# A change to a kernel

A Trainium2 kernel in Tile. Each change is traced through the code before it is run; then its result is given, and at the end why.

## The inputs

From the reference program:

~~~python
D_MODEL = 2048
BATCH = 1
SEQ = 256
DEPTH = 1
N_FOX_HEADS = 8
FOX_HEAD_DIM = D_MODEL // 16
FOX_WIDTH = N_FOX_HEADS * FOX_HEAD_DIM
N_MLSTM_HEADS = 4
MLSTM_V_DIM = D_MODEL // 8
MLSTM_QK_DIM = MLSTM_V_DIM // 2
MLSTM_WIDTH = N_MLSTM_HEADS * MLSTM_V_DIM
MLSTM_QK_WIDTH = N_MLSTM_HEADS * MLSTM_QK_DIM
MIX_WIDTH = FOX_WIDTH + MLSTM_WIDTH
CONV_WIDTH = 4
D_FF = ((8 * D_MODEL // 3 + 255) // 256) * 256
Q_BLOCK = 128
MLSTM_CHUNK = 64
N_ADA = 9
ALPHA = (2 * DEPTH) ** 0.25
BETA = (8 * DEPTH) ** -0.25
LN_EPS = 1e-5
COL_FOX_Q = 0
COL_FOX_K = COL_FOX_Q + FOX_WIDTH
COL_FOX_V = COL_FOX_K + FOX_WIDTH
COL_FOX_F = COL_FOX_V + FOX_WIDTH
COL_MLSTM_Q = COL_FOX_F + N_FOX_HEADS
COL_MLSTM_K = COL_MLSTM_Q + MLSTM_QK_WIDTH
COL_MLSTM_V = COL_MLSTM_K + MLSTM_QK_WIDTH
COL_MLSTM_I = COL_MLSTM_V + MLSTM_WIDTH
COL_MLSTM_F = COL_MLSTM_I + N_MLSTM_HEADS
COL_MLSTM_O = COL_MLSTM_F + N_MLSTM_HEADS
IN_WIDTH = COL_MLSTM_O + MLSTM_WIDTH
_drawn_inputs = setup_inputs
def setup_inputs(seed: int = 0) -> dict:
    key = jax.random.key(seed)
    ks = jax.random.split(key, 24)
    f32 = jnp.float32
    def nrm(k, shape, s):
        return jax.random.normal(k, shape, f32) * s
    D = D_MODEL
    return {
        'x': nrm(ks[0], (BATCH, SEQ, D), 1.0),
        'c': nrm(ks[1], (BATCH, D), 1.0),
        'w_ada': nrm(ks[2], (DEPTH, D, N_ADA * D), 0.1 * D ** -0.5),
        'b_ada': nrm(ks[3], (DEPTH, N_ADA * D), 0.01),
        'ffn1_w_in': nrm(ks[4], (DEPTH, D, 2 * D_FF), D ** -0.5),
        'ffn1_w_out': nrm(ks[5], (DEPTH, D_FF, D), BETA * D_FF ** -0.5),
        'ln1_g': 1.0 + nrm(ks[6], (DEPTH, D), 0.05),
        'ln1_b': nrm(ks[7], (DEPTH, D), 0.02),
        'w_in': nrm(ks[8], (DEPTH, D, IN_WIDTH), D ** -0.5),
        'fox_f_bias': jnp.linspace(1.0, 6.0, N_FOX_HEADS, dtype=f32)[None, :] + nrm(ks[9], (DEPTH, N_FOX_HEADS), 0.1),
        'mlstm_conv_w': nrm(ks[10], (DEPTH, CONV_WIDTH, 2 * MLSTM_QK_WIDTH), CONV_WIDTH ** -0.5),
        'mlstm_conv_b': nrm(ks[11], (DEPTH, 2 * MLSTM_QK_WIDTH), 0.02),
        'mlstm_i_bias': nrm(ks[12], (DEPTH, N_MLSTM_HEADS), 0.1),
        'mlstm_f_bias': jnp.linspace(3.0, 6.0, N_MLSTM_HEADS, dtype=f32)[None, :] + nrm(ks[13], (DEPTH, N_MLSTM_HEADS), 0.1),
        'mlstm_norm_g': 1.0 + nrm(ks[14], (DEPTH, MLSTM_WIDTH), 0.05),
        'w_out': nrm(ks[15], (DEPTH, MIX_WIDTH, D), BETA * MIX_WIDTH ** -0.5),
        'ln2_g': 1.0 + nrm(ks[16], (DEPTH, D), 0.05),
        'ln2_b': nrm(ks[17], (DEPTH, D), 0.02),
        'ffn2_w_in': nrm(ks[18], (DEPTH, D, 2 * D_FF), D ** -0.5),
        'ffn2_w_out': nrm(ks[19], (DEPTH, D_FF, D), BETA * D_FF ** -0.5),
        'ln3_g': 1.0 + nrm(ks[20], (DEPTH, D), 0.05),
        'ln3_b': nrm(ks[21], (DEPTH, D), 0.02),
    }
def setup_inputs(seed=0):
    import zlib
    import numpy as np
    out = dict(_drawn_inputs(seed))
    spreads = {}
    factors = {'b_ada': 5.098,
     'mlstm_conv_b': 7.331,
     'mlstm_i_bias': 200.0,
     'mlstm_norm_g': 6.076,
     'ln2_b': 2.802,
     'ln3_b': 2.772}
    for name, (base, spread) in spreads.items():
        noise = np.random.default_rng([zlib.crc32(name.encode()), seed]).standard_normal(out[name].shape)
        drawn = base * np.exp(spread * noise) if base else spread * noise
        out[name] = __import__('jax').numpy.asarray(drawn.astype(out[name].dtype))
    for name, factor in factors.items():
        out[name] = (out[name] * factor).astype(out[name].dtype)
    return out
~~~

## The kernel

This version passes the check below. Parts that the changes do not touch are left out, as marked.

~~~python
from contextlib import ExitStack
import concourse.bass as bass
import concourse.tile as tile
from concourse import mybir
from concourse._compat import with_exitstack
F32 = mybir.dt.float32
F32R = mybir.dt.float32r
AF = mybir.ActivationFunctionType
ALU = mybir.AluOpType
AX = mybir.AxisListType
PSUM = bass.MemoryType.PSUM
P = 128
T = 256
D = 2048
KD = D // P
DFF = 5632
KF = DFF // P
ALPHA = 2.0 ** 0.25
EPS = 1e-5
NFH = 8
NMH = 4
MV = 256
C_FQ, C_FK, C_FV = 0, 1024, 2048
C_MQ, C_MK, C_MV, C_MO = 3080, 3592, 4104, 5136
QK_SCALE = 128.0 ** -0.5
NEG = -1.0e30
class Rows:
    def __init__(self, sizes, tile_of):
        self.parts = []
        for i, n in enumerate(sizes):
            first = sum(sizes[:i])
            self.parts.append((first, first + n, tile_of(i, n)))
    def __getitem__(self, key):
        p, k, t = key
        a, b = (k.start, k.stop) if isinstance(k, slice) else (k, k + 1)
        first, tile_ = next((f, x) for f, e, x in self.parts if f <= a and b <= e)
        return tile_[p, slice(a - first, b - first) if isinstance(k, slice) else k - first, t]
@with_exitstack
def layer_kernel(
# ... lines 40 to 45 left out
):
    nc = tc.nc
    V, S, G_, PE, SP = nc.vector, nc.scalar, nc.gpsimd, nc.tensor, nc.sync
    cst = ctx.enter_context(tc.tile_pool(name="cst", bufs=1))
    wp = ctx.enter_context(tc.tile_pool(name="wp", bufs=1))
    def gap(pool, nbytes, name):
        pool.tile([P, nbytes // 4], F32, tag=name, name=name)
    wp.tile([P, 4, 520], F32, tag="raw", bufs=3, name="raw_place")
    gap(wp, 320, "gap_hi")
    wp.tile([P, 1024], F32R, tag="hi", bufs=6, name="hi_place")
    wp.tile([P, 10], F32, tag="sums", bufs=4, name="sums_place")
    wp.tile([P, 2, 3], F32, tag="nm", bufs=4, name="nm_place")
    wp.tile([P, 1024], F32R, tag="lo", bufs=6, name="lo_place")
    ap = ctx.enter_context(tc.tile_pool(name="ap", bufs=1))
    sm = ctx.enter_context(tc.tile_pool(name="sm", bufs=2))
    pm = ctx.enter_context(tc.tile_pool(name="pm", bufs=5, space=PSUM))
    pa = ctx.enter_context(tc.tile_pool(name="pa", bufs=3, space=PSUM))
    def mm_tile(name):
        return pm.tile([P, 512], F32, tag="mm", name=name)
    def aux_tile(name):
        return pa.tile([P, 512], F32, tag="aux", name=name)
    ident = cst.tile([P, P], F32, name="ident")
# ... lines 68 to 70 left out
    tri = ap.tile([P, 2 * P], F32, tag="ahi", name="tri")
# ... lines 72 to 74 left out
    trir = cst.tile([P, 2 * P], F32R, name="trir")
# ... lines 76 to 78 left out
    crow = ap.tile([KD, P], F32, tag="alo", name="crow")
    SP.dma_start(crow, c[0].rearrange("(k p) -> k p", p=P))
    res = cst.tile([P, 2, D], F32, name="res")
    for a in range(2):
        SP.dma_start(res[:, a, :], x[0, a * P:(a + 1) * P, :])
    csil = cst.tile([P, KD], F32, name="csil")
    cps = aux_tile("cps")
    PE.transpose(cps[:, :KD], crow, ident[:KD, :KD])
    S.activation(csil, cps[:, :KD], AF.Silu)
    bcol = cst.tile([P, 9, KD], F32, name="bcol")
    mhalf = cst.tile([P, 8], F32, name="mhalf")
    G_.memset(mhalf, -0.5)
    def load_bcol():
        brow = ap.tile([72, 2, P], F32, tag="ahi", name="brow")
        SP.dma_start(brow, b_ada[0].rearrange("(h r p) -> r h p", h=2, p=P))
        bps = aux_tile("bps")
        for i in range(2):
            PE.transpose(bps[:, i * 72:(i + 1) * 72], brow[:, i, :], ident[:72, :72])
        V.tensor_copy(bcol.rearrange("p v k -> p (v k)"), bps[:, :144])
        for v in (1, 4, 7):
            V.tensor_scalar_add(bcol[:, v, :], bcol[:, v, :], 1.0)
    gbias = cst.tile([P, 16], F32, name="gbias")
    hcol = cst.tile([P, 8, 6], F32, name="hcol")
    def load_mixer_smalls():
        hrow = ap.tile([6, 1024], F32, tag="acc", name="hrow")
# ... lines 104 to 114 left out
    def split(src, hi, lo):
        S.copy(hi, src)
        V.tensor_tensor(out=lo, in0=src, in1=hi.bitcast(F32), op=ALU.subtract)
    scsh = cst.tile([P, 9, KD], F32, name="scsh")
    gate = cst.tile([P, D], F32, name="gate")
    def pair_cols(v, j):
        return w_ada[0, :, v * D:(v + 2) * D].rearrange("k (v n) -> k v n", v=2)[:, :, j * 512:(j + 1) * 512]
    def ada_acc(acc, raw, k):
        if k == 0:
            V.tensor_scalar_mul(acc, raw, csil[:, k:k + 1])
        else:
            V.scalar_tensor_tensor(out=acc, in0=raw, scalar=csil[:, k:k + 1], in1=acc,
                                   op0=ALU.mult, op1=ALU.add)
    def ada_split(acc, tag):
        ahi = ap.tile([P, 512], F32R, tag="ahi", name=f"ahi{tag}")
        alo = ap.tile([P, 512], F32R, tag="alo", name=f"alo{tag}")
        split(acc, ahi, alo)
        return ahi, alo
    def ada_sum(parts, tag):
        bc = aux_tile(f"bc{tag}")
        for i in range(2):
            PE.matmul(bc, onesr, parts[i], start=i == 0, stop=i == 1)
        return bc
    def ada_pair(v, js):
        for j in js:
            src = pair_cols(v, j)
            acc = ap.tile([P, 2, 512], F32, tag="acc", name=f"acc{v}_{j}")
            for k in range(KD):
                raw = ap.tile([P, 2, 512], F32, tag="araw", bufs=2, name=f"ar{v}_{j}_{k}")
                SP.dma_start(raw, src[k * P:(k + 1) * P])
                ada_acc(acc, raw, k)
                yield
            for i in range(2):
                parts = ada_split(acc[:, i, :], f"{v}_{j}_{i}")
                for _ in range(2):
                    yield PAUSE
                bc = ada_sum(parts, f"{v}_{j}_{i}")
                dg = ap.tile([P, 4, P], F32, tag="alo", name=f"dg{v}_{j}_{i}")
                V.tensor_tensor(out=dg, in0=bc.rearrange("p (a b) -> p a b", b=P),
                                in1=ident.unsqueeze(1).to_broadcast([P, 4, P]), op=ALU.mult)
                V.tensor_reduce(out=scsh[:, v + i, j * 4:(j + 1) * 4], in_=dg, axis=AX.X, op=ALU.add)
            cs = scsh[:, v:v + 2, j * 4:(j + 1) * 4]
            V.tensor_tensor(out=cs, in0=cs, in1=bcol[:, v:v + 2, j * 4:(j + 1) * 4], op=ALU.add)
    def ada_gate(v, s):
        for j in range(2):
            c0 = v * D + j * 1024
            acc = ap.tile([P, 1024], F32, tag="acc", name=f"acc{v}_{j}")
            for k in range(KD):
                raw = ap.tile([P, 1024], F32, tag="araw", bufs=2, name=f"ar{v}_{j}_{k}")
                SP.dma_start(raw, w_ada[0, k * P:(k + 1) * P, c0:c0 + 1024])
                ada_acc(acc, raw, k)
                yield
            G_.dma_start(gate[:, j * 1024:(j + 1) * 1024], b_ada[0:1, c0:c0 + 1024].to_broadcast([P, 1024]))
            for i in range(2):
                parts = ada_split(acc[:, i * 512:(i + 1) * 512], f"{v}_{j}_{i}")
                for _ in range(2):
                    yield PAUSE
                bc = ada_sum(parts, f"{v}_{j}_{i}")
                gs = gate[:, j * 1024 + i * 512:j * 1024 + (i + 1) * 512]
                V.scalar_tensor_tensor(out=gs, in0=bc, scalar=1.0, in1=gs, op0=ALU.add, op1=ALU.add)
                if s != 1.0:
                    V.tensor_scalar_mul(gs, gs, s)
    ada_left = {}
    PAUSE = 1
    def ada_queue(*parts):
        def gen():
            for p in parts:
                yield from p
                parts_done[0] += 1
                yield PAUSE
        ada_left["g"] = gen()
    parts_done = [0]
    owed = [0]
    def pump(n):
        owed[0] += n
        while owed[0] >= 1:
            if next(ada_left["g"], 0) is PAUSE:
                break
            owed[0] -= 1
    def need(n):
        while parts_done[0] < n and next(ada_left["g"], 0) != 0:
            owed[0] = 0
    def inv_root(dst, vv):
        G_.tensor_tensor(out=dst, in0=vv, in1=mhalf[:, :vv.shape[-1]], op=ALU.pow)
    def together(*gens):
        gens = list(gens)
        while gens:
            gens = [g for g in gens if next(g, 0) is None]
    def row_std(mv, rs, st, tag):
        V.bn_aggr(mv, st)
        yield
        V.tensor_scalar_add(mv[:, 1:2], mv[:, 1:2], EPS)
        yield
        inv_root(rs, mv[:, 1:2])
        yield
    def small(n, tag, name):
        return (wp if tag == "sums" else sm).tile([P, n], F32, tag=tag, bufs=4, name=name)
    def stat_tile(tag):
        return sm.tile([P, 4, 6], F32, tag="st", bufs=6, name=f"st_{tag}")
    seq = [0]
    def ntag():
        seq[0] += 1
        return str(seq[0])
    def modulate_both(v, j, rs, xT):
        xf = npool.tile([P, 4, T], F32, tag="xf", name=f"xf{ntag()}")
        n = xf.rearrange("p k t -> p (k t)").rearrange("p (a n) -> p a n", a=2)
        for a in range(2):
            S.activation(n[:, a, :], res[:, a, j * 512:(j + 1) * 512], AF.Identity, bias=rs[a][:, 1:2],
                         scale=rs[a][:, 0:1])
        yield
        tps = [aux_tile(f"tp{ntag()}") for _ in range(2)]
        for q in range(4):
            for a in range(2):
                PE.transpose(tps[q // 2][:, (2 * (q % 2) + a) * P:(2 * (q % 2) + a + 1) * P],
                             n[:, a, q * P:(q + 1) * P], ident)
        yield
        for q in range(4):
            k = 4 * j + q
            S.activation(xf[:, q, :], tps[q // 2][:, (q % 2) * T:(q % 2 + 1) * T], AF.Identity,
                         bias=scsh[:, v, k:k + 1], scale=scsh[:, v + 1, k:k + 1])
            hi, lo = (x[:, k, :] for x in xT)
            S.copy(hi, xf[:, q, :])
            yield
            V.tensor_tensor(out=lo, in0=xf[:, q, :], in1=hi.bitcast(F32), op=ALU.subtract)
            yield
    def modulate_tile(v, a, k0, nk, rs, xT, xs=None, on_v=False):
        ts_ = slice(a * P, (a + 1) * P)
        n = npool.tile([P, nk * P], F32, tag="n", bufs=2, name=f"n_{ntag()}")
        r = res[:, a, k0 * P:(k0 + nk) * P]
        if on_v:
            V.tensor_scalar(out=n, in0=r, scalar1=rs[:, 0:1], scalar2=rs[:, 1:2], op0=ALU.mult, op1=ALU.add)
        else:
            S.activation(n, r, AF.Identity, bias=rs[:, 1:2], scale=rs[:, 0:1])
        tp = aux_tile(f"tp{ntag()}")
# ... lines 249 to 252 left out
        xf = npool.tile([P, nk, P], F32, tag="xf" if xs is None else "xe", bufs=2 if xs is None else 6,
                        name=f"xf{ntag()}")
        for q in range(nk):
            k = k0 + q
            if q % 2:
                V.tensor_scalar(out=xf[:, q, :], in0=tpv[:, q, :], scalar1=scsh[:, v + 1, k:k + 1],
                                scalar2=scsh[:, v, k:k + 1], op0=ALU.mult, op1=ALU.add)
            else:
                S.activation(xf[:, q, :], tpv[:, q, :], AF.Identity,
                             bias=scsh[:, v, k:k + 1], scale=scsh[:, v + 1, k:k + 1])
            if xs is not None:
                xs[a, k] = xf[:, q, :]
        yield
        hi, lo = (x[:, k0:k0 + nk, ts_] for x in xT)
        S.copy(hi, xf)
        yield V.tensor_tensor(out=lo, in0=xf, in1=hi.bitcast(F32), op=ALU.subtract)
    def new_xT(tag):
        return (xp.tile([P, KD, T], F32R, name=f"xhi_{tag}"), xp.tile([P, KD, T], F32R, name=f"xlo_{tag}"))
    def load_w(src, nk, w, name, place=None):
        raw = wp.tile([P, nk, w], F32, tag="raw", bufs=3, name=f"raw_{name}")
        SP.dma_start(raw, src.rearrange("(k p) n -> p k n", p=P))
        h = nk // 2 if nk * w <= 2048 else nk // 4
        for q in range(nk // h):
            if place:
                for k in range(q * h, q * h + h):
                    hi, lo = place(k)
                    split(raw[:, k, :], hi, lo)
                    yield k, hi, lo
                continue
            hi = wp.tile([P, h, w], F32R, tag="hi", bufs=6, name=f"hi_{name}{q}")
            lo = wp.tile([P, h, w], F32R, tag="lo", bufs=6, name=f"lo_{name}{q}")
            split(raw[:, q * h:(q + 1) * h, :], hi, lo)
            for kk in range(h):
                yield q * h + kk, hi[:, kk, :], lo[:, kk, :]
    def mm3(o, ah, al, bh, bl, start, stop):
        PE.matmul(o, ah, bh, start=start, stop=False)
        PE.matmul(o, ah, bl, start=False, stop=False)
        return PE.matmul(o, al, bh, start=False, stop=stop)
    def cols_form_a(src, c0, outs, xT, name, npump, halves=(0, 1)):
        xhi, xlo = xT
        for kh in halves:
            for k8, hi, lo in load_w(src[kh * 1024:(kh + 1) * 1024, c0:c0 + 256], 8, 256, f"{name}_{kh}"):
                k = kh * 8 + k8
                for f in range(2):
                    fs = slice(f * P, (f + 1) * P)
                    mm3(outs[f], hi[:, fs], lo[:, fs], xhi[:, k, :], xlo[:, k, :],
                        k == 8 * halves[0], k == 8 * halves[-1] + 7)
            npump()
    def ffn_in(w, xT, hT, j0, tag, npump):
        for j in range(j0, DFF // 256):
            ps = [mm_tile(f"gu_{tag}{j}_{f}") for f in range(2)]
            for gu in range(2):
                cols_form_a(w, gu * DFF + j * 256, [p[:, gu * T:(gu + 1) * T] for p in ps], xT,
                            f"{tag}i{j}_{gu}", npump)
            for f in range(2):
                sg = sm.tile([P, T], F32, tag="sg", bufs=2, name=f"sg_{tag}{j}_{f}")
                S.activation(sg, ps[f][:, :T], AF.Silu)
                V.tensor_tensor(out=hT[:, 2 * j + f, :], in0=sg, in1=ps[f][:, T:], op=ALU.mult)
    def out_proj(w, rows, nk, tag, npump, finish, before=None, turn=0, nheld=3, spare=None):
        st = [stat_tile(f"{tag}{a}") for a in range(2)]
        col = 0
        late = []
        def catch_up(n):
            while n and late:
                if next(late[0], 0) == 0:
                    late.pop(0)
                else:
                    n -= 1
        for width in (1024, 512, 512):
            nb, kn = width // 512, 2048 // width
            nu = nk // kn
            ps = {(a, b): mm_tile(f"o_{tag}{col}{a}{b}") for b in range(nb) for a in range(2)}
            lastg = col + width == D
            held, kept, last = [], [], []
            def products(a, args, w=512, k0=turn, k1=(turn - 1) % nk):
                ts_ = slice(a * P, (a + 1) * P)
                for c in range(0, 512, w):
                    for k, hh, hl, hi, lo in args:
                        for b in range(nb):
                            bs = slice(b * 512 + c, b * 512 + c + w)
                            mm = mm3(ps[a, b][:, c:c + w], hh[:, ts_], hl[:, ts_], hi[:, bs], lo[:, bs],
                                     k == k0, k == k1 and c + w == 512)
                return mm
            def last_products(a, w=512):
                if a == 0:
                    last.append(products(a, held, w))
                    return
                args = held[:-kn] + kept + held[-kn:]
                with tc.issue_after(last[0].ins):
                    products(a, args, w, args[0][0] if kept and nu == nheld + 1 else None, args[-1][0])
            def add_up(a, ps=ps, col=col, bs=range(nb), w=512):
                for b in bs:
                    c0 = col + b * 512
                    for c in range(0, 512, w):
                        cs = slice(c0 + c, c0 + c + w)
                        r, p = res[:, a, cs], ps[a, b][:, c:c + w]
                        V.tensor_tensor(out=p, in0=p, in1=gate[:, cs], op=ALU.mult)
                        yield
                        V.scalar_tensor_tensor(out=r, in0=r, scalar=ALPHA, in1=p, op0=ALU.mult, op1=ALU.add)
                        yield
                    V.bn_stats(st[a][:, c0 // 512, :], res[:, a, c0:c0 + 512])
                    yield
            for i in range(nu):
                u = (i + turn // kn) % nu
                hs = []
                if before:
                    before(u * kn)
                keep = spare and lastg and i == nu - nheld - 1
                place, rows_ = spare() if keep else (None, rows)
                for k in range(u * kn, u * kn + kn, 2):
                    hs += rows_(k)
                for kk, hi, lo in load_w(w[u * kn * P:(u + 1) * kn * P, col:col + width], kn, width,
                                         f"{tag}o{col}_{u}", place):
                    arg = (u * kn + kk, *hs[kk], hi, lo)
                    if keep:
                        products(0, [arg])
                        kept.append(arg)
                    elif lastg and i >= nu - nheld or not lastg and i == nu - 1:
                        held.append(arg)
                    else:
                        for a in range(2):
                            products(a, [arg])
                if not lastg and i == nu - 1:
                    late += [add_up(a, bs=(b,)) for b in range(nb) for a in range(2)]
                    products(0, held)
                    catch_up(2)
                    products(1, held)
                else:
                    catch_up(2)
                if not lastg or i < nu - 4:
                    npump()
            if lastg:
                catch_up(99)
                finish(last_products, add_up, st)
            else:
                col += width
    def ln_params(g, b, tag):
        lg = lnp.tile([P, D], F32, tag="lg", name=f"lg_{tag}")
        lb = lnp.tile([P, D], F32, tag="lb", name=f"lb_{tag}")
        SP.dma_start(lg, g.to_broadcast([P, D]))
        SP.dma_start(lb, b.to_broadcast([P, D]))
        return lg, lb
    def ln_affine(a, rs, mv, lgb, sums, sq):
        for h in range(2):
            cs = slice(h * (D // 2), (h + 1) * (D // 2))
            r = res[:, a, cs]
            V.scalar_tensor_tensor(out=r, in0=r, scalar=mv[:, 0:1], in1=lgb[0][:, cs],
                                   op0=ALU.subtract, op1=ALU.mult)
            yield
# ... lines 402 to 428 left out
    def boundary(products, add_up, st, lgb, v, tag, xT, entry, nk):
        mv, rs, sums, mr = ([small(n, t, f"{t}_{tag}{a}") for a in range(2)]
                            for n, t in ((2, "mv"), (1, "rs"), (10, "sums"), (2, "mr")))
        xs = {}
        sq = ap.tile([P, 1024], F32, tag="araw", bufs=2, name=f"sq_{tag}")
        with tc.manual_schedule(engines={mybir.EngineType.DVE}):
            products(0, 256)
            products(1)
            for _ in add_up(0, w=256):
                pass
            together(row_std(mv[0], rs[0], st[0], f"{tag}a0"))
            aff = [ln_affine(a, rs[a], mv[a], lgb, sums[a], sq) for a in range(2)]
            lns = [ln_stats(mr[a], sums[a], f"{tag}m{a}") for a in range(2)]
            for _ in aff[0]:
                pass
            together(lns[0])
            together(lns[0])
            m = [[modulate_tile(v, a, k, 2, mr[a], xT, xs if k < 6 else None, a + k == 0) for k in range(0, 8, 2)]
                 + [modulate_tile(v, a, k, 2, mr[a], xT) for k in range(8, nk, 2)] for a in range(2)]
            m0, m1 = m
            next(m0[0])
            next(m0[1])
            for _ in add_up(1):
                pass
            together(row_std(mv[1], rs[1], st[1], f"{tag}a1"))
            next(m0[0])
# ... lines 455 to 471 left out
            next(m1[2])
            for i in range(3, len(m0)):
                next(m0[i])
                next(m1[i])
# ... lines 476 to 480 left out
                for b in (m0[i], m1[i]):
                    next(entry, None)
                    last = next(b)
        return last, mr, xs
    def to_out(products, add_up, st, lgb):
        mv, rs = ([small(n, t, f"{t}_last{a}") for a in range(2)] for n, t in ((2, "mv"), (1, "rs")))
        with tc.manual_schedule(engines={mybir.EngineType.DVE}):
            products(0, 256)
            products(1, 256)
            def first(a, j):
                r = res[:, a, j * 1024:(j + 1) * 1024]
                V.scalar_tensor_tensor(out=r, in0=r, scalar=mv[a][:, 0:1], in1=lgb[0][:, j * 1024:(j + 1) * 1024],
                                       op0=ALU.subtract, op1=ALU.mult)
            def second(a, c0, c1):
                r = res[:, a, c0:c1]
                V.scalar_tensor_tensor(out=r, in0=r, scalar=rs[a], in1=lgb[1][:, c0:c1], op0=ALU.mult, op1=ALU.add)
                SP.dma_start(out[0, a * P:(a + 1) * P, c0:c1], r)
            for a in range(2):
                for _ in add_up(a, w=256):
                    pass
                together(row_std(mv[a], rs[a], st[a], f"last{a}"))
                for j in range(2):
                    first(a, j)
                if a:
                    second(0, 1536, 2048)
                    second(1, 0, 256)
                    second(1, 256, 512)
                for j in range(a, 3 + a):
                    second(a, j * 512, (j + 1) * 512)
    def cols_1024(raws, xs, split_, load, ps, xT, npump, u0, u1):
        for a in range(2):
            for u, raw in enumerate(raws):
                for q in range(2):
                    k = 2 * u + q
                    for b in range(2):
                        PE.matmul(ps[a, b], xs[a, k], raw(q, b), start=k == 2 * u0, stop=False)
        for u in range(u0 + len(raws), u1):
            for k, hi, lo in split_.get(u) or load(u):
                for a in range(2):
                    ts_ = slice(a * P, (a + 1) * P)
                    for b in range(2):
                        bs = slice(b * 512, (b + 1) * 512)
                        mm3(ps[a, b], xT[0][:, k, ts_], xT[1][:, k, ts_], hi[:, bs], lo[:, bs],
                            k == 2 * u0, k == 2 * u1 - 1)
            npump()
    def entry_of(load, got, u0, u1):
        for u in range(u0, u1):
            got[u] = []
            for item in load(u):
                got[u].append(item)
                yield
    R_F, R_IN, R_OUT, R_MX, R_A, R_B = 1.25, 1.2, 1, 1.42, .9, .6
    NP = 2
    right = dict(side="right")
    def at(rate):
        return lambda: pump(rate)
    hp = tc.alloc_tile_pool(name="hp1", bufs=1)
    hT = Rows([8, 8, 4, KF - 20], lambda i, n: hp.tile([P, n, T], F32, tag=f"hT{i}", name=f"hT1_{i}"))
    h0 = [hp.tile([P, 2, T], F32R, name=f"h0_{i}") for i in range(2)]
    xp = tc.alloc_tile_pool(name="xp1", bufs=1, **right)
    npool = tc.alloc_tile_pool(name="np1", bufs=1, **right)
    xT = new_xT("f1")
    W1 = ffn1_w_in[0]
    def first_ada(j, ws=iter(())):
        src = pair_cols(0, j)
        if j % 2:
            acc = ap.tile([P, 2, 512], F32, tag="acc", name=f"acc0_{j}")
        else:
            acc = gate[:, :1024].rearrange("p (v n) -> p v n", v=2)
        for kk in range(8):
            if kk % 3 == 2:
                raws = []
                for h in range(2):
                    k = 2 * kk + h
                    raw = ap.tile([P, 2, 512], F32, tag="araw", bufs=2, name=f"ar0_{j}_{k}")
                    SP.dma_start(raw, src[k * P:(k + 1) * P])
                    raws.append(raw)
            else:
                raw = wp.tile([P, 2, 2, 512], F32, tag="raw", bufs=3, name=f"ar0_{j}_{kk}")
                for h in range(2):
                    k = 2 * kk + h
                    SP.dma_start(raw[:, h], src[k * P:(k + 1) * P])
                raws = [raw[:, h] for h in range(2)]
            for h in range(2):
                k = 2 * kk + h
                if k < KD - 1:
                    ada_acc(acc, raws[h], k)
                else:
                    for b in range(2):
                        bs = slice(b * 256, (b + 1) * 256)
                        ada_acc(acc[:, :, bs], raws[h][:, :, bs], k)
            if kk == 5:
                mb = modulate_both(0, j, rs0, xT)
            if kk in (5, 6):
                next(mb)
            yield
        cps = aux_tile(f"cp{j}"), mm_tile(f"cq{j}")
        def column(q):
            cp = cps[q % 2][:, q:q + 2]
            for v in range(2):
                PE.matmul(cp[:, v:v + 1], acc[:, v, q * P:(q + 1) * P], ones[:, 0:1], start=True, stop=True)
            k = 4 * j + q
            V.tensor_tensor(out=scsh[:, 0:2, k:k + 1], in0=cp.unsqueeze(2), in1=bcol[:, 0:2, k:k + 1], op=ALU.add)
        column(0)
        next(mb)
        column(1)
        next(mb)
        next(mb)
        column(2)
        next(ws, None)
        next(mb)
        column(3)
        next(mb)
        next(ws, None)
        for _ in mb:
            pass
        yield
    NS = 12
    def first_part(f0, f1):
        if f0 < KF:
            return hT[:, f0:f1, :]
        return gate[:, 1024 + (f0 - KF) * T:1024 + (f1 - KF) * T].rearrange("p (f t) -> p f t", t=T)
    def first_w(j, i):
        c0 = (i % 2) * DFF + i // 2 * 512
        for k, hi, lo in load_w(W1[j * 512:(j + 1) * 512, c0:c0 + 512], 4, 512, f"s{j}_{i}"):
            yield 4 * j + k, hi, lo
    def first_in(j, i, ws):
# ... lines 608 to 610 left out
        for h in range(2):
            for k, hi, lo in ws:
                for b, ps in enumerate(pss):
                    fs = slice((2 * b + h) * P, (2 * b + h + 1) * P)
                    mm3(ps[:, h * T:(h + 1) * T], hi[:, fs], lo[:, fs], xT[0][:, k, :], xT[1][:, k, :],
                        k == 4 * j, k == 4 * j + 3)
        for b, ps in enumerate(pss):
            f0 = 2 * NS * gu + 4 * q + 2 * b
            part = first_part(f0, f0 + 2).rearrange("p f t -> p (f t)")
            if j == 0:
                S.copy(part, ps)
            else:
                V.tensor_tensor(out=part, in0=part, in1=ps, op=ALU.add)
            if j == 3 and gu:
                for f in range(f0, f0 + 2):
                    sg = sm.tile([P, T], F32, tag="sg", bufs=2, name=f"sgs{f}")
# ... lines 627 to 629 left out
    def ws_halves():
        it = first_w(0, 0)
        for _ in range(2):
            ws.extend(next(it) for _ in range(2))
            yield
# ... lines 635 to 653 left out
    for j in range(4):
        fa = first_ada(j + 1) if j < 3 else load_mixer_smalls()
        for i in range(NS):
            first_in(j, i, ws if i + j == 0 else first_w(j, i))
            for _ in range(i not in (4, 9, 11)):
                next(fa, 0)
            if j == 3 and i > 2:
                pump(R_F)
    npool.release()
    ffn_in(W1, xT, hT, NS, "f1", at(R_IN))
    xp.release()
    lnp = tc.alloc_tile_pool(name="ln1", bufs=1, **right)
    lgb = ln_params(ln1_g, ln1_b, "1")
    for t in ("hhi", "hlo"):
        lnp.tile([P, 2, T], F32R, tag=t, bufs=6, name=f"{t}_place")
    gap(lnp, 320, "gap_h")
    need(1)
    W = w_in[0]
    def mo_raw(u):
        raw = wp.tile([P, 2, 1024], F32, tag="raw", bufs=3, name=f"raw_mo{u}")
        SP.dma_start(raw, W[u * 256:(u + 1) * 256, C_MO:C_MO + 1024].rearrange("(k p) n -> p k n", p=P))
        return lambda q, b: raw[:, q, b * 512:(b + 1) * 512]
    def mo_load(u):
        for k, hi, lo in load_w(W[u * 256:(u + 1) * 256, C_MO:C_MO + 1024], 2, 1024, f"mo_{u}"):
            yield 2 * u + k, hi, lo
    ent = {}
    def finish1(products, add_up, st):
        need(2)
        hp.release()
        ent["xp"] = tc.alloc_tile_pool(name="xp2", bufs=1)
        gap(ent["xp"], 544, "gap_x")
        ent["np"] = tc.alloc_tile_pool(name="np2", bufs=1)
        ent["f"] = (products, add_up, st)
    def h_rows(k):
        if first:
            hhi, hlo = first.pop()
        else:
            hhi = lnp.tile([P, 2, T], F32R, tag="hhi", bufs=6, name=f"hh{ntag()}")
            hlo = lnp.tile([P, 2, T], F32R, tag="hlo", bufs=6, name=f"hl{ntag()}")
        split(hT[:, k:k + 2, :], hhi, hlo)
        return [(hhi[:, q, :], hlo[:, q, :]) for q in range(2)]
    first = [h0]
    def spare1():
        ws = [hp.tile([P, 4, 512], F32R, tag=f"hT{i}", name=f"kept{i}") for i in range(2)]
        hs = hp.tile([P, 4, T], F32R, tag="hT2", name="kept2")
        free = [h0, (hs[:, 0:2, :], hs[:, 2:4, :])]
        def rows_(k):
            hi, lo = free.pop(0)
            split(hT[:, k:k + 2, :], hi, lo)
            return [(hi[:, q, :], lo[:, q, :]) for q in range(2)]
        return lambda k: (ws[0][:, k, :], ws[1][:, k, :]), rows_
    out_proj(ffn1_w_out[0], h_rows, KF, "f1", at(R_OUT), finish1, spare=spare1)
    xp, npool = ent["xp"], ent["np"]
    xT = new_xT("mx")
    raws = [mo_raw(u) for u in range(3)]
    mow = {}
    fence, _, xs = boundary(*ent["f"], lgb, 3, "1", xT, entry_of(mo_load, mow, 3, 6), KD)
    lnp.release()
    mps = {(a, b): mm_tile(f"mo{a}{b}") for a in range(2) for b in range(2)}
    with tc.issue_after(fence.ins):
        cols_1024(raws, xs, mow, mo_load, mps, xT, at(R_MX), 0, 8)
    npool.release()
    xhi, xlo = xT
    mx = tc.alloc_tile_pool(name="mx", bufs=1, **right)
    yF = mx.tile([P, NFH, T], F32, tag="yF", name="yF")
    def m_tile(name, dt=F32):
        return mx.tile([P, 2, MV + 2], dt, tag="m", bufs=9, name=name)
    yM = [m_tile(f"yM{h}") for h in range(NMH)]
    og = [m_tile(f"og{h}") for h in range(NMH)]
    mask2 = mx.tile([P, 2 * P], F32, name="mask2")
# ... lines 724 to 728 left out
    def advance(n):
        for g in list(side):
            if n == 0:
                break
            got = next(g, 0)
            if got == 0:
                side.remove(g)
            n -= got is not True
    def until(names):
        while not done.issuperset(names):
            advance(NP)
    def step():
        pump(R_MX)
        advance(NP)
    def wait(names):
        while not done.issuperset(names):
            yield True
    def cols_form_b(c0, col, ws, use, name):
        ps = {(a, b): mm_tile(f"b_{name}{col}{a}{b}") for b in range(len(ws)) for a in range(2)}
        cb = [sum(ws[:b]) for b in range(len(ws) + 1)]
        for u in range(4):
            for k4, hi, lo in load_w(W[u * 512:(u + 1) * 512, c0 + col:c0 + col + cb[-1]], 4, cb[-1],
                                     f"{name}{col}_{u}"):
                k = u * 4 + k4
                for a in range(2):
                    ts_ = slice(a * P, (a + 1) * P)
                    for b in range(len(ws)):
                        bs = slice(cb[b], cb[b + 1])
                        mm3(ps[a, b][:, :ws[b]], xhi[:, k, ts_], xlo[:, k, ts_], hi[:, bs], lo[:, bs],
                            k == 0, k == KD - 1)
            step()
        for b in range(len(ws)):
            for a in range(2):
                use(col + cb[b], a, ps[a, b], ws[b])
    def log_sigmoid(dst, src):
        ab = sm.tile([P, 2, 12], F32, tag="ab", bufs=1, name="ab")
        V.scalar_tensor_tensor(out=ab, in0=src, scalar=-1.0, in1=src, op0=ALU.mult, op1=ALU.max)
        S.activation(ab, ab, AF.Exp, scale=-1.0)
        S.activation(ab, ab, AF.Ln, bias=1.0)
        V.tensor_scalar_min(dst, src, 0.0)
        V.tensor_tensor(out=dst, in0=dst, in1=ab, op=ALU.subtract)
    def cumsum_col(dst, lf, n, tag):
        ps = aux_tile(f"cc_{tag}")
        PE.matmul(ps[:, 0:n], triu1[:, :P], lf[:, 0, :], start=True, stop=True)
        PE.matmul(ps[:, n:2 * n], ones, lf[:, 0, :], start=True, stop=False)
        PE.matmul(ps[:, n:2 * n], triu1[:, :P], lf[:, 1, :], start=False, stop=True)
        V.tensor_copy(dst, ps[:, :2 * n].rearrange("p (a n) -> p a n", a=2))
    def form_a_pair(ca, cb, name):
        ps = [mm_tile(f"pr_{name}{i}") for i in range(2)]
        cols_form_a(W, ca, [p[:, :T] for p in ps], xT, f"{name}a", step)
        cols_form_a(W, cb, [p[:, T:] for p in ps], xT, f"{name}b", step)
        return ps
    gz = mx.tile([P, 2, 16], F32, name="gz")
    def use_fv(col, a, ps, w):
        wv = min(w, 1024 - col)
        S.copy(yF[:, col // P:(col + wv) // P, a * P:(a + 1) * P], ps[:, :wv].rearrange("p (h n) -> p h n", n=P))
        if wv < w:
            V.tensor_tensor(out=gz[:, a, 0:8], in0=ps[:, wv:w], in1=gbias[:, 0:8], op=ALU.add)
    lg = mx.tile([P, 2, 12], F32, name="lg")
    ccol = mx.tile([P, 2, 12], F32, name="ccol")
    fcol, mcol = ccol[:, :, 0:8], ccol[:, :, 8:12]
    nfrow = [mx.tile([8, T], F32R, name=f"nfrow{i}") for i in range(2)]
    rowsel = mx.tile([8, 8], F32R, name="rowsel")
    V.tensor_copy(rowsel, ident[:8, :8])
    def fox_head(qs, h):
        yield from wait(["gates"])
        lps = aux_tile(f"lps{h}")
        s = mx.tile([P, 3 * P], F32, tag="s", bufs=2, name=f"s{h}")
        nm = wp.tile([P, 2, 3], F32, tag="nm", bufs=4, name=f"nm{h}")
# ... lines 798 to 818 left out
        if h in (2, 3):
            pT = mx.tile([P, 2, T + 4], F32, tag="u", bufs=2, name=f"pT{h}").rearrange("p a t -> p (a t)")
        else:
            pT = mx.tile([P, 3 * P], F32, tag="pT", bufs=2, name=f"pT{h}")
# ... lines 823 to 834 left out
    def use_mv(col, a, ps, w):
        wv = min(w, 1024 - col)
        for i in range(0, wv, MV):
            S.copy(yM[(col + i) // MV][:, a, :MV], ps[:, i:i + MV])
        if wv < w:
            V.tensor_tensor(out=gz[:, a, 12:16], in0=ps[:, wv:wv + 4], in1=gbias[:, 8:12], op=ALU.add)
            V.tensor_tensor(out=gz[:, a, 8:12], in0=ps[:, wv + 4:w], in1=gbias[:, 12:16], op=ALU.add)
    acol = mx.tile([P, 2, 4], F32, name="acol")
    nacol = mx.tile([P, 2, 4], F32, name="nacol")
    em = mx.tile([P, 2, 4], F32, name="em")
    ng = [mx.tile([4, T], F32R, name=f"ng{i}") for i in range(2)]
    gp = [mx.tile([4, P + T], F32, name=f"gp{i}") for i in range(2)]
# ... lines 847 to 850 left out
        ps = aux_tile("frow")
# ... lines 852 to 870 left out
        for _ in range(3):
# ... lines 872 to 894 left out
    ss = mx.tile([P, 2, NMH], F32, name="ss")
    def hm(h):
        return yM[h][:, :, :MV]
    def mlstm_head(o, h):
# ... lines 899 to 902 left out
        dm = mx.tile([P, T + P], F32, tag="dm", bufs=2, name=f"dm{h}")
# ... lines 904 to 920 left out
        for tt in range(2):
            dn = sm.tile([P, 2], F32, tag="dn", bufs=4, name=f"dn{h}{tt}")
# ... lines 923 to 930 left out
    rr = mx.tile([P, 8], F32, name="rr")
    def mlstm_rms():
        yield from wait([f"head{h}" for h in range(NMH)])
        V.tensor_scalar(out=ss, in0=ss, scalar1=1.0 / MV, scalar2=EPS, op0=ALU.mult, op1=ALU.add)
        inv_root(rr, ss.rearrange("p a n -> p (a n)"))
        done.add("rms")
        yield
# ... lines 938 to 962 left out
    cols_form_b(C_MV, 512, [256, 264], use_mv, "mv")
    side.append(gates())
    cols_form_b(C_MV, 0, [512], use_mv, "mv")
    def new_qk(name, before):
        until(before)
        return mx.tile([P, 2, T], F32, tag="qk", bufs=4, name=name)
    for j in range(2):
        ps = form_a_pair(C_MQ + j * 256, C_MK + j * 256, f"m{j}")
# ... lines 971 to 973 left out
        for i in range(2):
            u = mx.tile([P, 2, T + 4], F32, tag="u", bufs=2, name=f"u_{j}_{i}")
            V.memset(u[:, :, 0:4], 0.0)
            S.copy(u[:, :, 4:], ps[i].rearrange("p (a t) -> p a t", a=2))
            us.append(u)
            os_.append(new_qk(f"o_{2 * j + i}", ()))
        side.append(conv_heads(us, os_, 2 * j))
        side += [mlstm_head(o, 2 * j + i) for i, o in enumerate(os_)]
    side.append(mlstm_rms())
    side += [mlstm_out(h) for h in range(NMH)]
    for j in (2, 3, 0, 1):
        ps = form_a_pair(C_FQ + j * 256, C_FK + j * 256, f"f{j}")
        for i in range(2):
            h = 2 * j + i
            qs = new_qk(f"qs{h}", [f"o{h - 4}" if h >= 4 else f"qs{h + 4}"])
            S.mul(qs[:, 0, :], ps[i][:, :T], QK_SCALE)
            S.copy(qs[:, 1, :], ps[i][:, T:])
            side.append(fox_head(qs, h))
    cols_form_b(C_FV, 0, [512], use_fv, "fv")
    done.add("fv0")
    xp.release()
    lnp = tc.alloc_tile_pool(name="ln2", bufs=1)
    lgb = ln_params(ln2_g, ln2_b, "2")
    def before(k):
        until([f"row{i}" for i in (k, k + 1)])
        if k == 2:
            need(4)
    gap(lnp, 224, "gap_y")
    yhi, ylo = (lnp.tile([P, NFH, T], F32R, name=f"y{i}") for i in ("hi", "lo"))
    def y_rows(k):
        if k >= 8:
            return [m_parts[(k - 8) // 2, b] for b in range(2)]
        hi, lo = yhi[:, k:k + 2, :], ylo[:, k:k + 2, :]
        if f"parts{k}" not in done:
            split(yF[:, k:k + 2, :], hi, lo)
            done.add(f"parts{k}")
        return [(hi[:, q, :], lo[:, q, :]) for q in range(2)]
    W2 = ffn2_w_in[0]
    def gu_raw(u):
        raw = wp.tile([P, 2, 2, 512], F32, tag="raw", bufs=3, name=f"raw_gu{u}")
        src = W2[u * 256:(u + 1) * 256, :].rearrange("k (g n) -> k g n", g=2)[:, :, :512]
        for k in range(2):
            SP.dma_start(raw[:, k], src[k * P:(k + 1) * P])
        return lambda q, b: raw[:, q, b, :]
    def gu_load(u):
        raw = gu_raw(u)
        for k in range(2):
            hi = wp.tile([P, 1024], F32R, tag="hi", bufs=6, name=f"hi_gu{u}{k}")
            lo = wp.tile([P, 1024], F32R, tag="lo", bufs=6, name=f"lo_gu{u}{k}")
            for b in range(2):
                split(raw(k, b), hi[:, b * 512:(b + 1) * 512], lo[:, b * 512:(b + 1) * 512])
            yield 2 * u + k, hi, lo
    def finish2(products, add_up, st):
        mx.release()
        ent["xp"] = tc.alloc_tile_pool(name="xp3", bufs=1, **right)
        ent["np"] = tc.alloc_tile_pool(name="np3", bufs=1, **right)
        ent["f"] = (products, add_up, st)
    def spare2():
        los = [mx.tile([P, 512], F32R, tag="qk", bufs=4, name=f"lo_kept{k}") for k in range(4)]
        his = mx.tile([P, 4, 512], F32R, tag="yF", name="hi_kept")
        return lambda k: (his[:, k, :], los[k]), y_rows
    out_proj(w_out[0], y_rows, KD, "mx", step, finish2, before, 4, 3, spare2)
    xp, npool = ent["xp"], ent["np"]
    xT = new_xT("f2")
    raws = [gu_raw(u) for u in range(3)]
    guw = {}
    fence, mr2, xs = boundary(*ent["f"], lgb, 6, "2", xT, entry_of(gu_load, guw, 3, 4), 8)
    lnp.release()
    gups = {(a, g): mm_tile(f"ge{g}{a}") for a in range(2) for g in range(2)}
    with tc.issue_after(fence.ins):
        cols_1024(raws, xs, guw, gu_load, gups, xT, at(R_A), 0, 4)
    npool.release()
    hp = tc.alloc_tile_pool(name="hp2", bufs=1)
    hT = hp.tile([P, KF, T], F32, name="hT2")
    first.append([hp.tile([P, 2, T], F32R, name=f"h1_{i}") for i in range(2)])
    npool = tc.alloc_tile_pool(name="np4", bufs=1, **right)
    def part(a, g):
        i = 36 + 4 * a + 2 * g
        return hT[:, i:i + 2, :].rearrange("p f t -> p (f t)")
    for a in range(2):
        for g in range(2):
            S.copy(part(a, g), gups[a, g])
    def half_in(j, kh, tag):
        ps = [mm_tile(f"{tag}{j}_{f}") for f in range(2)]
        for gu in range(2):
            cols_form_a(W2, gu * DFF + j * 256, [p[:, gu * T:(gu + 1) * T] for p in ps], xT,
                        f"{tag}{j}_{gu}", at(R_B if kh else R_A), (kh,))
        return ps
    for j in range(2, 10):
        if j == 8:
            for _ in mb:
                pass
        if j in (7, 9):
            need(5 if j == 7 else 6)
            mb = modulate_both(6, 2 if j == 7 else 3, mr2, xT)
            next(mb)
        ps = half_in(j, 0, "fh")
        for f in range(2):
            i = 2 * j + f
            S.copy(hT[:, i, :], ps[f][:, :T])
            S.copy(hT[:, i + 16, :], ps[f][:, T:])
    for _ in mb:
        pass
    gups = {(a, g): mm_tile(f"gf{g}{a}") for a in range(2) for g in range(2)}
    cols_1024([], {}, {}, gu_load, gups, xT, at(R_B), 4, 8)
    for a in range(2):
        for g in range(2):
            V.tensor_tensor(out=part(a, g), in0=part(a, g), in1=gups[a, g], op=ALU.add)
        S.activation(part(a, 0), part(a, 0), AF.Silu)
        V.tensor_tensor(out=part(a, 0), in0=part(a, 0), in1=part(a, 1), op=ALU.mult)
    for j in range(2, 10):
        ps = half_in(j, 1, "fs")
        if j == 2:
            for a in range(2):
                tp = aux_tile(f"tpe{a}")
                for q in range(4):
                    PE.transpose(tp[:, q * P:(q + 1) * P], part(a, 0)[:, q * P:(q + 1) * P], ident)
                S.copy(hT[:, 0:4, a * P:(a + 1) * P], tp.rearrange("p (k t) -> p k t", k=4))
        for f in range(2):
            i = 2 * j + f
# ... lines 1094 to 1096 left out
            sg = sm.tile([P, T], F32, tag="sg", bufs=2, name=f"sgf{i}")
            S.activation(sg, g, AF.Silu)
            V.tensor_tensor(out=g, in0=sg, in1=u, op=ALU.mult)
    npool.release()
    ffn_in(W2, xT, hT, 10, "f2", at(R_B))
    need(7)
    xp.release()
    lnp = tc.alloc_tile_pool(name="ln3", bufs=1, **right)
    lgb = ln_params(ln3_g, ln3_b, "3")
    for t in ("hhi", "hlo"):
        lnp.tile([P, 2, T], F32R, tag=t, bufs=6, name=f"{t}_place")
    gap(lnp, 320, "gap_h")
    def finish3(products, add_up, st):
        to_out(products, add_up, st, lgb)
    out_proj(ffn2_w_out[0], h_rows, KF, "f2", at(R_B), finish3)
    hp.release()
    lnp.release()
_INS = ['x', 'c', 'w_ada', 'b_ada', 'ffn1_w_in', 'ffn1_w_out', 'ln1_g', 'ln1_b', 'w_in', 'fox_f_bias',
        'mlstm_conv_w', 'mlstm_conv_b', 'mlstm_i_bias', 'mlstm_f_bias', 'mlstm_norm_g', 'w_out',
        'ln2_g', 'ln2_b', 'ffn2_w_in', 'ffn2_w_out', 'ln3_g', 'ln3_b']
_OUTS = [((1, 256, 2048), 'float32')]
def kernel(**inputs):
# ... lines 1119 to 1125 left out
    for name in _INS:
        a = _np.ascontiguousarray(inputs[name])
        arrays[f"in_{name}_dram"] = a
        args.append(nc.dram_tensor(f"in_{name}_dram", a.shape, _mybir.dt.from_np(a.dtype), kind="ExternalInput").ap())
    for i, (shape, dtype) in enumerate(_OUTS):
        dt = _mybir.dt.from_np(_np.dtype(dtype))
        args.append(nc.dram_tensor(f"out_{i}_dram", shape, dt, kind="ExternalOutput").ap())
# ... lines 1133 to 1137 left out
~~~

## The check

Each version is built for the chip and then run in the instruction-level simulator with its race detector on. The run must end, and the outputs must be finite and agree with the reference within bounds. A version can fail by a data race, a semaphore race, a deadlock, NaN or inf, wrong values, a read of memory that it has not written, or a refusal by the build. The simulator fills memory that was never written with NaN and refuses most reads of bytes that still belong to an earlier tile. Tile gives a tile its slot at its first write; tiles of one tag take their slots in the order in which the code first writes them, while other ready work may be reordered; a deadlock over slots is found when the kernel is built. The race detector takes semaphore waits and drains, with what follows from them, as order. Queue order serves between TensorE's matmuls and transposes, except in the row-tile case below; on another engine it does not order a compute instruction's write after an earlier compute instruction's read, whatever the distance. It also counts as data races, when nothing orders them, two engines on one PSUM bank and 32-partition quadrant, reads included; two matmuls from different row tiles of one tiling mode into one bank and quadrant; and two Pool instructions in which different Q7 cores both read or both write the same 16 partitions, the cores being counted from each operand's start partition. A wait on an engine's compute instruction covers its earlier compute instructions. Most reads of SBUF or PSUM bytes last written under another tensor's name are refused, padding included.

## Change 1, to the kernel above

~~~diff
--- before.py
+++ after.py
@@ -142,8 +142,8 @@
             for k in range(KD):
                 raw = ap.tile([P, 2, 512], F32, tag="araw", bufs=2, name=f"ar{v}_{j}_{k}")
                 SP.dma_start(raw, src[k * P:(k + 1) * P])
-                ada_acc(acc, raw, k)
-                yield
+                landing.append((acc, raw, k))
+                yield PAUSE if k == KD - 1 else None
             for i in range(2):
                 parts = ada_split(acc[:, i, :], f"{v}_{j}_{i}")
                 for _ in range(2):
@@ -162,8 +162,8 @@
             for k in range(KD):
                 raw = ap.tile([P, 1024], F32, tag="araw", bufs=2, name=f"ar{v}_{j}_{k}")
                 SP.dma_start(raw, w_ada[0, k * P:(k + 1) * P, c0:c0 + 1024])
-                ada_acc(acc, raw, k)
-                yield
+                landing.append((acc, raw, k))
+                yield PAUSE if k == KD - 1 else None
             G_.dma_start(gate[:, j * 1024:(j + 1) * 1024], b_ada[0:1, c0:c0 + 1024].to_broadcast([P, 1024]))
             for i in range(2):
                 parts = ada_split(acc[:, i * 512:(i + 1) * 512], f"{v}_{j}_{i}")
@@ -185,14 +185,20 @@
         ada_left["g"] = gen()
     parts_done = [0]
     owed = [0]
+    landing = []
+    def add_landed():
+        while landing:
+            ada_acc(*landing.pop(0))
     def pump(n):
+        add_landed()
         owed[0] += n
-        while owed[0] >= 1:
+        while owed[0] >= 1 and len(landing) < 2:
             if next(ada_left["g"], 0) is PAUSE:
                 break
             owed[0] -= 1
     def need(n):
         while parts_done[0] < n and next(ada_left["g"], 0) != 0:
+            add_landed()
             owed[0] = 0
     def inv_root(dst, vv):
         G_.tensor_tensor(out=dst, in0=vv, in1=mhalf[:, :vv.shape[-1]], op=ALU.pow)
@@ -377,8 +383,10 @@
                     products(0, held)
                     catch_up(2)
                     products(1, held)
-                else:
+                elif nu > 4:
                     catch_up(2)
+                elif not lastg:
+                    catch_up(3)
                 if not lastg or i < nu - 4:
                     npump()
             if lastg:
@@ -507,7 +515,7 @@
                     second(1, 256, 512)
                 for j in range(a, 3 + a):
                     second(a, j * 512, (j + 1) * 512)
-    def cols_1024(raws, xs, split_, load, ps, xT, npump, u0, u1):
+    def cols_1024(raws, xs, split_, load, ps, xT, npump, u0, u1, before=None):
         for a in range(2):
             for u, raw in enumerate(raws):
                 for q in range(2):
@@ -515,6 +523,8 @@
                     for b in range(2):
                         PE.matmul(ps[a, b], xs[a, k], raw(q, b), start=k == 2 * u0, stop=False)
         for u in range(u0 + len(raws), u1):
+            if before:
+                before(u)
             for k, hi, lo in split_.get(u) or load(u):
                 for a in range(2):
                     ts_ = slice(a * P, (a + 1) * P)
@@ -1063,19 +1073,26 @@
         if j == 8:
             for _ in mb:
                 pass
-        if j in (7, 9):
-            need(5 if j == 7 else 6)
-            mb = modulate_both(6, 2 if j == 7 else 3, mr2, xT)
+        if j == 7:
+            need(5)
+            mb = modulate_both(6, 2, mr2, xT)
             next(mb)
         ps = half_in(j, 0, "fh")
         for f in range(2):
             i = 2 * j + f
             S.copy(hT[:, i, :], ps[f][:, :T])
             S.copy(hT[:, i + 16, :], ps[f][:, T:])
-    for _ in mb:
-        pass
+    def last_features(u):
+        if u == 5:
+            need(6)
+            mb.append(modulate_both(6, 3, mr2, xT))
+            next(mb[0])
+        if u == 6:
+            for _ in mb[0]:
+                pass
+    mb = []
     gups = {(a, g): mm_tile(f"gf{g}{a}") for a in range(2) for g in range(2)}
-    cols_1024([], {}, {}, gu_load, gups, xT, at(R_B), 4, 8)
+    cols_1024([], {}, {}, gu_load, gups, xT, at(R_B), 4, 8, last_features)
     for a in range(2):
         for g in range(2):
             V.tensor_tensor(out=part(a, g), in0=part(a, g), in1=gups[a, g], op=ALU.add)
~~~

### Trace

1. The diff, hunk by hunk.
 - `ada_pair`: `ada_acc` is replaced by `landing.append(...)`, and the k=15 yield becomes PAUSE. It touches tags `araw` (2 slots) and `acc`.
 - `ada_gate`: the same.
 - `pump`/`need`: `add_landed()` issues the owed accumulations. `pump` flushes first and stops at two entries; `need` flushes after each `next`.
 - `out_proj`: the catch-up count is 2 for nu > 4, 3 for nu = 4 when not last, and none in the last group with nu = 4. It touches PSUM tag `mm`.
 - `cols_1024`: a `before(u)` hook.
 - FFN2: features 12..15 move from j=9 into `last_features`, at u=5 and u=6.

2. FFN2 order. `cols_1024(..., 4, 8, last_features)` reads k=2u, 2u+1. `modulate_both(6, 2, ...)` fills k=8..11 and is drained at j=8, before u=4 and u=5. `modulate_both(6, 3, ...)` fills k=12..15: its first step is at u=5 and it is drained at the head of u=6, ahead of the matmuls on k=12. `half_in(j, 0)` reads only k<8. `mb = []` is set before the call, and the name is free for the closure. `xf` in `np4` has one slot, and its first user is finished at j=8. This closes.

3. Catch-up in `w_out`. Group 0 leaves 4 `add_up` generators of 3 steps, 12 in all. Steps issued: 2 at i=7, then 3+3+3 in group 1, then 2 at its i=3, so 13 of 18. Group 0's four banks are all read before group 2's first matmul is written. Group 1's two banks plus group 2's two make 4 of the 5 `mm` slots. `catch_up(99)` issues the other 5 steps before `finish`. For nu=22 and nu=11 the branch is `catch_up(2)`, as before. This closes.

4. Can a split run before its last accumulation? In `pump`, k=15 yields PAUSE and the next `pump` calls `add_landed()` before resuming. In `need`, `next` comes first, so a `need` entered right at that PAUSE would split too early. That requires `parts_done` still below n at such a point, so the states must be counted. The `ada_queue(...)` call is in left-out lines. The needs fit this order: gate 2 (need 1, before `out_proj`), pair 3 over four j (need 2, before the boundary with v=3), then gate 5 and the pieces of pair 6.

5. Count to `need(1)`. Pumps: i=3..11 gives 9 at 1.25; `ffn_in` j=12..21 gives 10·2·2 = 40 at 1.2. Each chunk takes 16 loads, the last pausing, then four PAUSEs; a part's end adds one more PAUSE.
 - Pumps 1 to 9 load k0..k10, owed .25. Pump 13 loads k14 and k15 (PAUSE), owed 1.05. Pumps 14 to 17 pause, owed 5.85.
 - Pumps 18 to 24 take two loads each (k0..k13), pump 25 takes k14, pump 26 takes k15. Pumps 27 to 30 pause; pump 31 ends part 1, owed 7.65.
 - Pair 3, j=0: pumps 32 to 38 take k0..k13, 39 takes k14 and k15, 40 to 43 pause. j=1: pumps 44 to 49 take k0..k11, owed 2.25.
 So `need(1)` finds `parts_done` = 1 and does nothing.

6. Count to `finish1`. `out_proj` pumps 22 + 11 + 7 (`i < nu - 4` with nu=11) = 40 times at 1.
 - 1: k12, k13. 2: k14, k15. 3 to 6: pauses, owed 5.25.
 - j=2: 7 to 11 take k0..k9, 12 to 16 take k10..k14, 17 takes k15, 18 to 21 pause.
 - j=3: 22 to 26 take k0..k9, 27 to 31 take k10..k14, 32 takes k15, 33 to 36 pause. 37 ends part 2, owed 6.25.
 - Part 3: 38 takes k0, k1; 39 takes k2, k3; 40 takes k4, k5.
 `landing` holds two entries, k4 and k5. `need(2)` sees `parts_done` = 2, its loop does not run, and nothing is flushed.

7. What follows with two entries pending? Both `araw` slots hold k4 and k5, whose only readers are accumulations not yet issued. `boundary` makes `sq = ap.tile([P, 1024], F32, tag="araw", bufs=2, ...)` and hands it to `ln_affine`. The lines that write it are left out, but it is scratch beside `sums`, which feeds `ln_stats` and then `mr`, which `modulate_tile` reads. The first write of `sq` needs an `araw` slot, and so needs `ada_acc` of k4 or k5.

8. Could VectorE run those accumulations early, since other ready work may be reordered? The next flush is the first `npump()` in `cols_1024`, and that call stands inside `with tc.issue_after(fence.ins):`. The fence is `last`, the value of `yield V.tensor_tensor(out=lo, ...)` in `modulate_tile`, so it is a VectorE instruction. Every VectorE instruction traced in that block gets an edge behind it, `ada_acc` included. The fence needs a tile modulated with `mr`, hence the sums, hence `sq`, hence a slot, hence `ada_acc`, which must follow the fence. That is a cycle. Formerly each accumulation was issued beside its load, before `boundary`, so both slots could come free.

9. Robustness of the count. Part 2 ends at `out_proj` pump 37 of 40. If the unseen queue made it end after pump 40, the loop in `need(2)` would flush and `sq` would get its slot. With one pending entry the other slot would do. Owed is 3.25 at pump 40, so two per pump is the steady state there.

10. Remaining needs. With four assumed hidden steps for the second `C_FV` group, 52 pumps at 1.42 finish parts 3 and 4 before `need(4)`. The next five pumps end in the pauses of part 5 with `landing` empty, so `boundary` 2 has its slot. Part 5 is done before `need(5)` and part 6 before `need(6)`. The early split of step 4 is not met on these counts.

11. Weighing. The FFN2 move and the catch-up counts hold. The first fault met is at the first boundary: both `araw` slots are held by accumulations that `issue_after` puts behind an instruction that itself needs a slot for `sq`. If the inferred queue order is right, the cycle holds on every schedule, and the build should report a deadlock over slots. The doubt lies in the unseen queue and the left-out lines of `ln_affine`.

Verdict before the run: it deadlocks (chance of passing: 24 in 100).

### Result

The version deadlocked.

~~~text
DeadlockException: Deadlock detected!
Tile raw_mo_3_8370 (needed by I-8371, InstDMACopy from kernel.py::279) is waiting for a slot of tag 'raw' of pool 'wp' (bufs=3); all of that tag's slots are held by raw_mo0_8107, raw_mo1_8109, raw_mo2_8111.
Tile sq_1_8121 (needed by I-8256, InstActivation from kernel.py::416) is waiting for a slot of tag 'araw' of pool 'ap' (bufs=2); all of that tag's slots are held by ar6_0_4_8010, ar6_0_5_8012.
If the tiles on a line above must be live at the same time, raise bufs= for their tag or give some of them another tag.
  line 1150, in kernel: with _tile.TileContext(nc) as tc:
~~~

## Trying a fix

Steps 6 to 8 hold: `sq_1_8121` waits for `araw`, held by `ar6_0_4_8010` and `ar6_0_5_8012`, k4 and k5, though of pair 6. `boundary` must flush `landing` before `sq`; `need` must flush before resuming, against step 4's early split. The `raw` line follows from that wait.

~~~diff
--- before.py
+++ after.py
@@ -198,4 +198,5 @@
             owed[0] -= 1
     def need(n):
+        add_landed()
         while parts_done[0] < n and next(ada_left["g"], 0) != 0:
             add_landed()
@@ -439,4 +440,5 @@
                             for n, t in ((2, "mv"), (1, "rs"), (10, "sums"), (2, "mr")))
         xs = {}
+        add_landed()
         sq = ap.tile([P, 1024], F32, tag="araw", bufs=2, name=f"sq_{tag}")
         with tc.manual_schedule(engines={mybir.EngineType.DVE}):
~~~

Both pending accumulations are now traced before either boundary and outside `issue_after`, so they need only their loads and both `araw` slots can come free for `sq`. No tile or byte is added. The remaining risk is a second fault behind the first, in the moved features, the catch-up counts or the left-out queue; the printed counts for these close, which makes a pass likely. Chance of passing: 85 in 100.

The patched version passed the check.

The run confirms that the slot cycle is gone; the patched version was not run on a chip. The patch cures the fault, giving up the deferral past `boundary`. "`boundary` must flush" is too strong: `need(2)` in `finish1` now empties `landing` first. No run tested the early split, so none shows that flush necessary for it. "The printed counts for these close" and the `raw` reading partly guess at left-out lines.

## Why change 1 failed

A tile keeps its slot until its traced readers have finished, so when a tag is full, the readers that would free its slots must not all wait on work that needs a later tile of that tag. The full tag comes from the build's message, and the edge that closes the cycle comes from `issue_after`. Before the change, `ada_acc` stood directly after each DMA, so both `araw` readers were traced ahead of `boundary` and outside the fenced block.

On a chip. The build stops while the instructions are being ordered, so no program exists and nothing reaches a chip.

The trace in hindsight. The forecast was right. Steps 6 to 8 decided it, and a recount of steps 5 and 6 agrees with the indices in the message.

Step 4 guessed at the left-out queue with "then gate 5 and the pieces of pair 6"; `ar6_0_4_8010` shows that a piece of pair 6 comes directly after pair 3.

Step 9 is false in "two per pump is the steady state there": at rate 1, owed 3.25 would fall to .25 after three more pumps, and then one load per pump follows.

Steps 7 and 8 relied on hidden lines of `ln_affine`; the result settles that `sq` is written and needs the slot. Step 10 rested on assumed lines and is not settled; the patched version flushes before that boundary too.

To carry over. When a change defers a reader of a tile to a later call, check at each following user of the same tag whether that reader has been issued, above all before a region fenced with `issue_after`.
